# A change to a kernel

A Trainium2 kernel in Tile for eight cores. Each change is traced through the code before it is run; then its result is given, and at the end why.

## The inputs

From the reference program:

~~~python
D_MODEL = 2048
BATCH = 1
SEQ = 512
DEPTH = 1
D_MIX = D_MODEL
HEAD_DIM = 64
RWKV_WIDTH = D_MIX // 2
FOX_WIDTH = D_MIX - RWKV_WIDTH
RWKV_HEADS = RWKV_WIDTH // HEAD_DIM
FOX_HEADS = FOX_WIDTH // HEAD_DIM
DECAY_LORA = max(32, int(round(1.8 * D_MODEL ** 0.5 / 32)) * 32)
ICLR_LORA = max(32, int(round(1.8 * D_MODEL ** 0.5 / 32)) * 32)
GATE_LORA = max(32, int(round(0.6 * D_MODEL ** 0.8 / 32)) * 32)
RWKV_COLS = 3 * RWKV_WIDTH + DECAY_LORA + ICLR_LORA + GATE_LORA
FOX_COLS = 3 * FOX_WIDTH + FOX_HEADS
N_IN = RWKV_COLS + FOX_COLS
D_FF = -(-(8 * D_MODEL) // (3 * 256)) * 256
PLE_DIM = 256
BLOCK_Q = 128
RMS_EPS = 1e-6
GN_EPS = 64e-5
kernel_name = "rwkv7_fox_hybrid_layer"
~~~

The reference program's inputs, by name, type and shape, before any split over the cores:

~~~text
x: bfloat16 [1, 512, 2048]
p: bfloat16 [1, 1, 512, 256]
attn_norm_g: bfloat16 [1, 2048]
w_in: bfloat16 [1, 2048, 6608]
shift_mu: bfloat16 [1, 3520]
w0: bfloat16 [1, 1024]
w2: bfloat16 [1, 96, 1024]
a0: bfloat16 [1, 1024]
a2: bfloat16 [1, 96, 1024]
g2: bfloat16 [1, 256, 1024]
k_k: bfloat16 [1, 1024]
k_a: bfloat16 [1, 1024]
r_k: bfloat16 [1, 16, 64]
lnx_g: bfloat16 [1, 1024]
lnx_b: bfloat16 [1, 1024]
q_norm_g: bfloat16 [1, 64]
k_norm_g: bfloat16 [1, 64]
fgate_b: bfloat16 [1, 16]
w_out: bfloat16 [1, 2048, 2048]
ffn_norm_g: bfloat16 [1, 2048]
w_gate: bfloat16 [1, 2048, 5632]
w_up: bfloat16 [1, 2048, 5632]
w_down: bfloat16 [1, 5632, 2048]
ple_proj: bfloat16 [1, 256, 2048]
ple_norm_g: bfloat16 [1, 2048]
ple_gate_norm_g: bfloat16 [1, 2048]
ple_gate_w: bfloat16 [1, 2048, 2048]
ple_gate_b: bfloat16 [1, 2048]
~~~

## The kernel

This version passes the check below. Parts that the changes do not touch are left out, as marked.

~~~python
import math
import ml_dtypes
import numpy as np
import concourse.bass as bass
import concourse.tile as tile
from concourse import mybir
F32 = mybir.dt.float32
BF16 = mybir.dt.bfloat16
FP16 = mybir.dt.float16
I32 = mybir.dt.int32
A = mybir.AluOpType
AF = mybir.ActivationFunctionType
AX = mybir.AxisListType
ALL = ("core_a", "core_b", "hbm")
P = 128
D = 2048
S = 512
NH = 2
T = S // NH
NB = T // P
CH = 64
NC = T // CH
N2 = S // CH
KT = D // P
DFF = 5632 // 8
W_SHARD = D // 8
def input_shard_spec():
    last3 = (None, None, ALL)
    last2 = (None, ALL)
    return {
        "w0": last2, "w2": last3, "a0": last2, "a2": last3, "g2": last3,
        "k_k": last2, "k_a": last2, "r_k": (None, ALL, None),
        "lnx_g": last2, "lnx_b": last2, "fgate_b": last2,
        "w_out": last3, "ffn_norm_g": last2,
        "w_gate": last3, "w_up": last3, "w_down": last3,
        "ple_proj": last3, "ple_norm_g": last2, "ple_gate_norm_g": last2,
        "ple_gate_w": last3, "ple_gate_b": last2,
    }
# ... lines 39 to 58 left out
def kernel(tc, ins, outs):
    nc = tc.nc
    out = outs[0]
    V, SC, G, PE, SY = nc.vector, nc.scalar, nc.gpsimd, nc.tensor, nc.sync
# ... lines 63 to 65 left out
    persist = tc.tile_pool(name="persist", bufs=1)
    pers = persist.__enter__()
    ctr = [0]
    def mk(pool, shape, dt, name, **kw):
        ctr[0] += 1
        return pool.tile(list(shape), dt, name="%s_%d" % (name, ctr[0]), **kw)
# ... lines 72 to 95 left out
    def load_vec(name, ap, n=1, rows=(0, P), eng=G):
        s = sum(w for _, w in slot.values())
        slot[name] = (s, n)
        eng.dma_start(vecs[rows[0]:rows[1], s:s + n], ap)
    def vec(name, k=0):
        s, _ = slot[name]
        return vf[:, s + k:s + k + 1]
    stA_cm = tc.tile_pool(name="stageA", bufs=1)
    stA = stA_cm.__enter__()
    xn_blocks = []
    wg = mk(pers, [P, KT, 640], BF16, "wg")
    x = ins["x"]
    w_in = ins["w_in"]
    wl = mk(stA, [P, KT, P], BF16, "wl")
    G.memset(wl[:], 0.0)
    def wcols(off, n):
        return w_in[0, :, bass.ds(off, n)].rearrange("(k p) c -> p k c", p=P)
    def xload(b):
        t = wg[:].rearrange("p k c -> p (k c)")[:, b * D:(b + 1) * D]
        for i in range(2):
            SY.dma_start(t[:, i * 1024:(i + 1) * 1024], x[0, b * P:(b + 1) * P, i * 1024:(i + 1) * 1024])
        xn_blocks.append(t)
    def ksplit(dst, src, n):
        step = KT // n
        for i in range(n):
            SY.dma_start(dst[:, i * step:(i + 1) * step, :],
                         src[i * step * P:(i + 1) * step * P, :].rearrange("(k p) c -> p k c", p=P))
    w2t = mk(pers, [P, P], BF16, "w2t")
# ... lines 124 to 126 left out
    G.memset(a2t[:], 0.0)
    wcol = {nm: mk(stA, [P, KT, P], BF16, "w_" + nm) for nm in ("k", "r", "v", "fv", "q", "fk")}
    wbase = {"k": 1024, "r": 0, "v": 2048, "fv": 5568, "q": 3520, "fk": 4544}
    def wload(nm):
        ksplit(wcol[nm], w_in[0, :, bass.ds(pid * P + wbase[nm], P)], 2)
    xload(0)
    xload(1)
    SY.dma_start(tb[:, 0:P], table[:, 0:P])
    g16 = mk(stA, [KT, P], BF16, "g16")
    SY.dma_start(g16[:], ins["attn_norm_g"][0, :].rearrange("(k p) -> k p", p=P))
    xload(2)
    xload(3)
    with nc.allow_non_contiguous_dma("per-channel vectors"):
# ... lines 140 to 142 left out
        for nm in ("w0", "a0", "k_k", "k_a", "lnx_g", "lnx_b"):
            load_vec(nm, ins[nm][0, :].unsqueeze(1))
        load_vec("r_k", ins["r_k"][0, :, :].flatten().unsqueeze(1))
        load_vec("fb", ins["fgate_b"][0, :].unsqueeze(1), 1, (112, 114))
        for nm in ("q_norm_g", "k_norm_g"):
            load_vec(nm, ins[nm][0, :].unsqueeze(1), 1, (0, 64))
            s = slot[nm][0]
            G.dma_start(vecs[64:128, s:s + 1], ins[nm][0, :].unsqueeze(1))
        for nm in ("ffn_norm_g", "ple_gate_norm_g"):
            load_vec(nm, ins[nm][0, :].rearrange("(k p) -> p k", p=P), 2)
    mu_l = ins["shift_mu"]
    lparts = [(0, 16, 3072, 16), (32, 16, 3168, 16), (64, 16, 3264, 16), (96, 16, 3392, 16), (112, 2, 6592, 2)]
    for (c0, n, base, step) in lparts:
        SY.dma_start(wl[:, :, c0:c0 + n], wcols(pid * step + base, n))
    def mu_load(rows, col, off):
        with nc.allow_non_contiguous_dma("per-channel vectors"):
            SY.dma_start(vecs[rows[0]:rows[1], col:col + 1], mu_l[0, off].unsqueeze(1))
    for (c0, n, base, step) in lparts[0:4]:
        mu_load((c0, c0 + n), 0, bass.ds(pid * step + base, n))
    wload("k")
    mu_load((0, P), slot["mu_k"][0], bass.ds(pid * P + 1024, P))
    SY.dma_start(tb[:, P:], table[:, P:])
    wload("r")
    mu_load((0, P), slot["mu_r"][0], bass.ds(pid * P, P))
    SY.dma_start(w2t[0:96, :], ins["w2"][0, :, :])
    SY.dma_start(a2t[0:96, :], ins["a2"][0, :, :])
    SY.dma_start(g2t[:], ins["g2"][0, :, :].rearrange("(k p) c -> p k c", p=P))
    wload("v")
    mu_load((0, P), slot["mu_v"][0], bass.ds(pid * P + 2048, P))
    SY.dma_start(ft[:], ftable[:])
    nvec = sum(w for _, w in slot.values())
    def derived(name, src, m, a):
        s = sum(w for _, w in slot.values())
        slot[name] = (s, 1)
        V.tensor_scalar(vf[:, s:s + 1], vec(src), float(m), float(a), A.mult, A.add)
    blkr = mk(pers, [P, P], BF16, "blkr")
    def vec_setup():
        V.tensor_copy(vf[:, 4:nvec], vecs[:, 4:nvec])
        derived("kk2", "k_k", 1024.0, 0.0)
        derived("omka", "k_a", -1.0, 1.0)
        derived("qg8", "q_norm_g", 0.125, 0.0)
    def mu_setup(nm):
        i = slot["mu_" + nm][0]
        V.tensor_copy(vf[:, i:i + 1], vecs[:, i:i + 1])
        derived("om_" + nm, "mu_" + nm, -1.0, 1.0)
    def const_setup():
        G.tensor_scalar(blkr[:], cm["blk"], vec("r_k"), None, A.mult)
    lsc = mk(pers, [P, 1], F32, "lsc")
    V.memset(lsc[:], -1.0)
    V.memset(lsc[0:32, :], 2.0)
    lcl = mk(pers, [P, 2], F32, "lcl")
    for i, sg in enumerate((1.0, -1.0)):
        V.memset(lcl[:, i:i + 1], sg * 40.0)
        V.memset(lcl[0:32, i:i + 1], sg * 20.0)
    gTf = mk(pers, [P, KT], F32, "gTf")
    wout = mk(pers, [P, KT, W_SHARD], BF16, "wout")
    wpp = mk(pers, [P, 2, W_SHARD], BF16, "wpp")
    xo = mk(pers, [P, 4, W_SHARD], BF16, "xo")
    pn = mk(stA, [P, 4, 256], BF16, "pn")
    pngb = mk(pers, [P, 2, W_SHARD], BF16, "pngb")
    e_un = mk(pers, [P, 4, W_SHARD], F32, "e_un")
    ess = mk(pers, [P, 4], F32, "ess")
    YW = 2 * T + 4
    yall32 = [mk(pers, [P, 8, YW // 2], F32, "yall") for _ in range(NH)]
    yall = [t[:].bitcast(BF16) for t in yall32]
    h1all32 = [mk(pers, [P, 8, YW // 2], F32, "h1all") for _ in range(NH)]
    h1all = [t[:].bitcast(BF16) for t in h1all32]
    mix_cm = tc.tile_pool(name="mix", bufs=1, side="right")
    mx = mix_cm.__enter__()
    lr = mk(mx, [P, 4 * S], BF16, "lr")
    ps_cm = tc.tile_pool(name="ps", bufs=1, space=bass.MemoryType.PSUM)
    ps = ps_cm.__enter__()
    def pacc(shape, dt=F32, name="acc"):
        return mk(ps, shape, dt, name, tag="acc", bufs=3)
    def pmix(shape, dt=F32, name="mixp"):
        return mk(ps, shape, dt, name, tag="mixp", bufs=3)
    def rsqrt(dst, ssum):
        SC.activation(dst, ssum, AF.Ln, scale=1.0 / D, bias=epsb[0:dst.shape[0], 1:2])
        return SC.activation(dst, dst, AF.Exp, scale=-0.5)
    def bcast_rows(rs, nb, pool, dst):
        pb = pmix([P, nb * P], F32, "rsb")
        dg = mk(pool, [P, nb, P], F32, "dg", tag="dg")
        for b in range(nb):
            V.tensor_scalar(dg[:, b, :], identf, rs[:, b:b + 1], None, A.mult)
            PE.matmul(pb[:, b * P:(b + 1) * P], onesf, dg[:, b, :], start=True, stop=True)
        SC.copy(dst, pb[:])
    def sigmoid(dst, z, scale):
        SC.activation(dst, z, AF.Exp, scale=scale)
        SC.activation(dst, dst, AF.Ln, bias=1.0)
        SC.activation(dst, dst, AF.Exp, scale=-1.0)
    rsx = mk(pers, [P, 4], F32, "rsx")
    xT = mk(stA, [P, KT, S], FP16, "xT")
    kT = mk(mx, [P, S], FP16, "kT")
    vt = mk(mx, [P, 4, 2, P], BF16, "vt")
    G.memset(vt[:], 0.0)
    ctile = mk(mx, [P, S], BF16, "ctile")
    G.memset(ctile[:], 0.0)
    qz = mk(mx, [P, 2, S], FP16, "qz")
    G.memset(qz[:], 0.0)
    st0 = mk(mx, [P, CH], BF16, "st0")
    G.memset(st0[:], 0.0)
    ysend32 = [mk(pers, [P, YW // 2], F32, "ysend") for _ in range(NH)]
    ysend = [t[:].bitcast(BF16) for t in ysend32]
    h1send32, h1send = ysend32, ysend
    h1 = [mk(pers, [P, 2, T], F32, "h1") for _ in range(NH)]
    def w(name, dt=F32, shape=None, tag=None, bufs=1):
        return mk(mx, shape or [P, S], dt, name, tag=tag or name, bufs=bufs)
    rsp = mk(pers, [P, 8], F32, "rsp")
    def xstats(h):
        ts = slice(h * T, (h + 1) * T)
        for b in range(NB):
            i = h * NB + b
            x3 = xn_blocks[i].rearrange("p (k t) -> p k t", k=8)
            SC.activation(xT[:, b * 4:(b + 1) * 4, ts], x3[:, 0:4], AF.Square, accum_out=rsp[:, i:i + 1])
            V.scalar_tensor_tensor(xT[:, 8 + b * 4:8 + (b + 1) * 4, ts], x3[:, 4:8], 1.0, x3[:, 4:8], A.mult, A.mult,
                                   accum_out=rsp[:, 4 + i:5 + i])
        r = rsx[:, h * NB:(h + 1) * NB]
        V.tensor_tensor(r, rsp[:, h * NB:(h + 1) * NB], rsp[:, 4 + h * NB:4 + (h + 1) * NB], A.add)
        rsqrt(r, r)
        dgx = mk(stA, [P, NB, P], FP16, "dgx", tag="dgx", bufs=2)
        for b in range(NB):
            V.tensor_scalar(dgx[:, b, :], cm["ident"], rsx[:, h * NB + b:h * NB + b + 1], None, A.mult)
        return dgx
    def xstage(h, dgx):
        ts = slice(h * T, (h + 1) * T)
        for k4 in range(0, KT, 2):
            pt = pmix([P, 2, T], F32, "xtp")
            for k in range(2):
                for b in range(NB):
                    PE.matmul(pt[:, k, b * P:(b + 1) * P],
                              xn_blocks[h * NB + b][:, (k4 + k) * P:(k4 + k + 1) * P], dgx[:, b, :],
                              start=True, stop=True)
            if (k4 // 2) % 2 == 0:
                V.tensor_tensor(xT[:, k4:k4 + 2, ts], pt[:],
                                gTf[:, k4:k4 + 2].unsqueeze(2).to_broadcast([P, 2, T]), A.mult)
            else:
                for k in range(2):
                    SC.activation(xT[:, k4 + k, ts], pt[:, k, :], AF.Copy, scale=gTf[:, k4 + k:k4 + k + 1])
    def proj(wt):
        p = pacc([P, S])
        for k in range(KT):
            PE.matmul(p[:], wt[:, k, :], xT[:, k, :], start=(k == 0), stop=(k == KT - 1))
        return p
    def shift(nm, p, dst):
        t1 = w("sh1")
        SC.activation(t1[:], p[:], AF.Copy, scale=vec("om_" + nm))
        V.scalar_tensor_tensor(dst[:, 1:S], p[:, 0:S - 1], vec("mu_" + nm), t1[:, 1:S], A.mult, A.add)
        SC.copy(dst[:, 0:1], t1[:, 0:1])
    sv = {}
    fox_blocks = [0]
    us_l = w("us_l")
    def stageA_lora():
        us, t1 = us_l, w("sh1")
        ls = w("ls", BF16, [16, 4 * S], tag="mn")
        l = ls[:].rearrange("p (g t) -> p g t", g=4)
        e = w("lex", tag="s1")
        pp = []
        for h in range(NH):
            ts, o = slice(h * T, (h + 1) * T), h * T
            p = pacc([P, T])
            for k in range(KT):
                PE.matmul(p[:], wl[:, k, :], xT[:, k, ts], start=(k == 0), stop=(k == KT - 1))
            pp.append(p)
            SC.activation(t1[:, ts], p[:], AF.Copy, scale=vec("om_l"))
            V.scalar_tensor_tensor(us[:, o + 1:o + T], p[:, 0:T - 1], vec("mu_l"), t1[:, o + 1:o + T], A.mult, A.add)
            if h:
                V.scalar_tensor_tensor(us[:, o:o + 1], pp[0][:, T - 1:T], vec("mu_l"), t1[:, o:o + 1], A.mult, A.add)
            else:
                V.tensor_copy(us[:, 0:1], t1[:, 0:1])
            V.tensor_scalar(e[:, ts], us[:, ts], lcl[:, 0:1], lcl[:, 1:2], A.min, A.max)
            G.tensor_copy(l[:, 1, ts], us[32:48, ts])
            sigmoid(e[:, ts], e[:, ts], lsc[:])
            V.tensor_scalar(l[:, 0, ts], e[0:16, ts], -2.0, 1.0, A.mult, A.add)
            SC.copy(l[:, 2, ts], e[64:80, ts])
            G.tensor_copy(l[:, 3, ts], e[96:112, ts])
        ag(cc, lr[:], ls[:], "R p f -> S (R p) f", sems[0])
        return ls
    def fgate():
        us = us_l
        z = w("fz", tag="s8")
        r = slice(96, 128)
        SC.activation(z[r, :], us[r, :], AF.Identity, bias=vec("fb")[r, :])
        az = w("faz", tag="s7")
        SC.activation(az[r, :], z[r, :], AF.Abs)
        SC.activation(az[r, :], az[r, :], AF.Exp, scale=-1.0)
        SC.activation(az[r, :], az[r, :], AF.Ln, bias=1.0)
        V.tensor_scalar(z[r, :], z[r, :], 0.0, None, A.min)
        G.tensor_tensor(z[r, :], z[r, :], az[r, :], A.subtract)
        c = w("fc", tag="s6")
        V.tensor_tensor_scan(c[r, :], cm["ones"][r, 0:1].to_broadcast([32, S]), z[r, :], 0.0, A.mult, A.add)
        G.tensor_copy(ctile[96:128, :], c[r, :])
        r1 = w("fr1", tag="s8")
        G.tensor_tensor(r1[r, :], c[r, :], ctile[96:128, :], A.subtract)
        G.tensor_copy(ctile[64:96, :], r1[r, :])
        mid = w("fmid", BF16, tag="s7")
        G.tensor_copy(mid[r, :], r1[r, :])
        G.tensor_tensor(ctile[32:64, :], r1[r, :], mid[r, :], A.subtract)
    def stageA_rkv(nm):
        p = proj(wcol[nm])
        us = w("us_" + nm, FP16 if nm == "v" else F32)
        shift(nm, p, us)
        sv[nm] = us
    def stageA_fox():
        p = pacc([P, 4, P])
        for b in range(4):
            for k in range(KT):
                PE.matmul(p[:, b, :], xT[:, k, b * P:(b + 1) * P], wcol["fv"][:, k, :],
                          start=(k == 0), stop=(k == KT - 1))
            yield 1.0
        for b in range(4):
            dst = vt[:, b, :, :].rearrange("p h d -> p (h d)").rearrange("p (x j) -> p x j", x=4)[:, 0::3, :]
            SC.copy(dst, p[:, b, :].rearrange("p (h j) -> p h j", h=2))
        for nm, gv_ in (("q", "qg8"), ("fk", "k_norm_g")):
            q = pacc([P, S])
            for k in range(KT):
                PE.matmul(q[:], wcol[nm][:, k, :], xT[:, k, :], start=(k == 0), stop=(k == KT - 1))
                if k % 4 == 3:
                    yield 1.0
            sq = w("fsq", BF16)
            SC.activation(sq[:], q[:], AF.Square)
            sp = pacc([P, S])
            PE.matmul(sp[:], cm["blkmean"], sq[:], start=True, stop=True)
            rn = w("frn", tag="sh1")
            SC.activation(rn[:], sp[:], AF.Ln, bias=epsb[:, 1:2])
            SC.activation(rn[:], rn[:], AF.Exp, scale=-0.5)
            if nm == "q":
                for hh in range(2):
                    s = slice(hh * 64, hh * 64 + 64)
                    V.scalar_tensor_tensor(qz[s, hh, :], q[s, :], vec(gv_)[s, :], rn[s, :], A.mult, A.mult)
            else:
                V.scalar_tensor_tensor(kT[:], q[:], vec(gv_), rn[:], A.mult, A.mult)
            yield 0.3
    def c3(ap):
        return ap.rearrange("p (c t) -> p c t", t=CH)
    HS = [slice(h * CH, (h + 1) * CH) for h in range(2)]
    def cc_(c):
        return slice(c * CH, (c + 1) * CH)
    def hmm(dst, lhsT, rhs, first=True, last=True, free=False):
        for hs in HS:
            PE.matmul(dst(hs), lhsT(hs), rhs(hs), start=first, stop=last, skip_group_check=free)
    def mC(name):
        return cm[name].unsqueeze(1).to_broadcast([P, NC, CH])
    def rwkv():
# ... lines 386 to 444 left out
        kb = w("kb", BF16)
# ... lines 446 to 456 left out
        def pair(name, g, dt=BF16, shape=None, tag=None):
            if g == 0:
                pairs[name] = w(name, dt, [P, NH] + (shape or [NC, CH]), tag=tag)
            return pairs[name][:, g]
        def grams(g, lh, rh, mask, name):
            p = pmix([P, NC, CH])
            for i, c in enumerate(cs[g]):
                hmm(lambda hs: p[hs, i, :], lambda hs: lh[hs, cc_(c)], lambda hs: rh[hs, cc_(c)])
            o = pair(name, g)
            V.tensor_tensor(o, p[:], mC(mask), A.mult)
            return o
# ... lines 468 to 472 left out
        for g in range(NH):
# ... lines 474 to 479 left out
            X = mk(ps, [P, NC, 2, CH], F32, "X", tag="X", bufs=2)
# ... lines 481 to 486 left out
        def extras():
            for g in range(NH):
# ... lines 489 to 492 left out
                RT = pair("RT", g, FP16, [2, NC, CH], "s3")
# ... lines 494 to 497 left out
                for nm, src in (("bh", bh), ("kh", kh)):
# ... lines 499 to 504 left out
                    q[g][nm] = tok
                    yield
        ex = extras()
        for j in range(6):
            for g in range(NH):
                d = q[g]
                xs = pair("xs", g, BF16, [NC, 2 * CH], "s6")
                SC.copy(xs, d["X"][:].rearrange("p c x t -> p c (x t)"))
                AT, Am = d["AT"], d["Am"]
                if j < 5:
                    p1 = pmix([P, NC, CH])
                    for i in range(NC):
                        hmm(lambda hs: p1[hs, i, :], lambda hs: Am[hs, i, :], lambda hs: AT[hs, i, :])
                    AT2 = pair("AT%d" % ((j + 1) % 2), g)
                    V.tensor_copy(AT2, p1[:])
                if j < 4:
                    p2 = pmix([P, NC, CH])
                    for i in range(NC):
                        hmm(lambda hs: p2[hs, i, :], lambda hs: AT[hs, i, :], lambda hs: Am[hs, i, :])
                    Am2 = pair("Am%d" % ((j + 1) % 2), g)
                    (V.tensor_copy if g else SC.copy)(Am2, p2[:])
                for i in range(NC):
                    hmm(lambda hs: d["X"][hs, i, :, :].rearrange("p x t -> p (x t)"), lambda hs: AT[hs, i, :],
# ... lines 528 to 532 left out
                next(ex, None)
                yield 1.0
        for _ in ex:
            pass
        for g in range(NH):
            d = q[g]
            mn = pair("mnb", g, BF16, [NC, 2, CH])
            SC.copy(mn, d["X"][:])
            d["mn"] = mn
            RT, vc = d["RT"], d["vc"]
            dpc = pair("dpc", g)
            G.tensor_tensor(dpc, cm["fold"].unsqueeze(1).to_broadcast([P, NC, CH]),
                            pc[:, g * NC:(g + 1) * NC].to_broadcast([P, NC, CH]), A.mult)
            gtp = pmix([P, NC, CH])
            for i in range(NC):
                hmm(lambda hs: gtp[hs, i, :], lambda hs: mn[hs, i, 0, :], lambda hs: d["bh"][hs, i, :])
            GT = pair("GT", g)
            V.tensor_tensor(GT, gtp[:], dpc, A.add)
            rpp = pmix([P, NC, CH])
            for i in range(NC):
                hmm(lambda hs: rpp[hs, i, :], lambda hs: mn[hs, i, 0, :], lambda hs: RT[hs, 0, i, :])
            r2 = pair("r2", g)
            V.tensor_tensor(r2, rpp[:], c3(rt32[:, g * T:(g + 1) * T]), A.add)
            yp = mk(ps, [P, NC, CH], F32, "yp", tag="X", bufs=2)
            PE.matmul(yp[:].rearrange("p c t -> p (c t)"), zb[:, 0:P], zb[:, 0:T], start=True, stop=False, skip_group_check=True)
            for i in range(NC):
                hmm(lambda hs: yp[hs, i, :], lambda hs: mn[hs, i, 1, :], lambda hs: RT[hs, 0, i, :], False, False, True)
                hmm(lambda hs: yp[hs, i, :], lambda hs: vc[hs, i, :], lambda hs: RT[hs, 1, i, :], False, False, True)
            d["GT"], d["r2"], d["yp"] = GT, r2, yp
            yield 0.5
        s0 = st0
        for c in range(N2):
            g, i = divmod(c, NC)
            d = q[g]
            if c < N2 - 1:
                sp_ = pmix([P, CH])
                PE.matmul(sp_[:], zb[:, 0:P], zb[:, 0:CH], start=True, stop=False, skip_group_check=True)
                hmm(lambda hs: sp_[hs, :], lambda hs: d["bh"][hs, i, :], lambda hs: d["mn"][hs, i, 1, :], False, False, True)
                hmm(lambda hs: sp_[hs, :], lambda hs: d["kh"][hs, i, :], lambda hs: d["vc"][hs, i, :], False, False, True)
                hmm(lambda hs: sp_[hs, :], lambda hs: d["GT"][hs, i, :], lambda hs: s0[hs, :], False, True, True)
# ... lines 573 to 575 left out
            s0 = s1
            yield 0.4
            if i == NC - 1:
                yield from post(g, d["yp"], rk, v, gv)
                while fox_blocks[0] < (g + 1) * NB:
                    yield 0.0
                ysend_ag(g)
    def post(h, yp, rk, v, gv):
        ts = slice(h * T, (h + 1) * T)
        yb = w("yb", shape=[P, T], tag=("s8", "s6")[h])
        SC.copy(yb[:], yp[:].rearrange("p c t -> p (c t)"))
        ycp = pmix([P, T])
        PE.matmul(ycp[:], centerf, yb[:], start=True, stop=True)
        bp = pmix([P, T])
        PE.matmul(bp[:], blkr[:], rk[:, ts], start=True, stop=True)
        ysq = w("ysq", BF16, [P, T])
        SC.activation(ysq[:], ycp[:], AF.Square)
        yield 0.3
        vp2 = pmix([P, T])
        PE.matmul(vp2[:], cm["blkmean"], ysq[:], start=True, stop=True)
        rstd = w("rstd", shape=[P, T], tag="s4")
        SC.activation(rstd[:], vp2[:], AF.Ln, bias=epsb[:, 0:1])
        SC.activation(rstd[:], rstd[:], AF.Exp, scale=-0.5)
        bv = w("bv", shape=[P, T], tag=("s8", "s6")[h])
        V.tensor_tensor(bv[:], bp[:], v[:, ts], A.mult)
        yn = w("yn", shape=[P, T], tag="s5")
        V.tensor_tensor(yn[:], ycp[:], rstd[:], A.mult)
        V.tensor_scalar(yn[:], yn[:], vec("lnx_g"), vec("lnx_b"), A.mult, A.add)
        V.tensor_tensor(yn[:], yn[:], bv[:], A.add)
        V.tensor_tensor(ysend[h][:, 0:T], yn[:], gv[:, ts], A.mult)
        yield 0.3
    def fox():
        for qb in range(4):
            nk = (qb + 1) * P
            prs, pts = [], []
            for hh in range(2):
                sp = pacc([P, nk])
                PE.matmul(sp[:], qz[:, hh, qb * P:(qb + 1) * P], kT[:, 0:nk], start=True, stop=False)
                PE.matmul(sp[:, qb * P:nk], cm["ident"], cm["neg"], start=False, stop=False)
                PE.matmul(sp[:], cm["sel%d" % hh], ctile[:, 0:nk], start=False, stop=True)
                nm_ = w("nmax", F32, [P, 1], bufs=2)
                V.tensor_reduce(nm_[:], sp[:], AX.X, A.max, negate=True)
                pr = w("pr", FP16, [P, S], bufs=2)
                sm = w("sm", F32, [P, 1], bufs=2)
                SC.activation(pr[:, 0:nk], sp[:], AF.Exp, bias=nm_[:], accum_out=sm[:])
                V.reciprocal(sm[:], sm[:])
                dg = w("fdg", FP16, [P, P], bufs=2)
                V.tensor_scalar(dg[:], cm["ident"], sm[:], None, A.mult)
                prs.append((pr, dg))
                yield 0.7
            for hh in range(2):
                pr, dg = prs[hh]
                tp = pacc([P, nk])
                for kb in range(qb + 1):
                    PE.matmul(tp[:, kb * P:(kb + 1) * P], pr[:, kb * P:(kb + 1) * P], dg[:], start=True, stop=True)
                pt = w("pt%d" % hh, BF16, [P, S])
                if hh == 0:
                    V.tensor_copy(pt[:, 0:nk], tp[:])
                else:
                    SC.copy(pt[:, 0:nk], tp[:])
                pts.append(pt)
                yield 0.6
            op = pacc([P, P], name="op")
            n = 0
            for hh in range(2):
                for kb in range(qb + 1):
                    PE.matmul(op[:], vt[:, kb, hh, :], pts[hh][:, kb * P:(kb + 1) * P],
                              start=(n == 0), stop=(n == 2 * (qb + 1) - 1))
                    n += 1
            h, b = divmod(qb, NB)
            SC.copy(ysend[h][:, T + b * P:T + (b + 1) * P], op[:])
            fox_blocks[0] += 1
            yield 0.1
    def ple_pre():
        pT = mk(mx, [P, 2, S], BF16, "pT")
        for k in range(2):
            pt = pmix([P, S], BF16)
            for b in range(4):
                PE.transpose(pt[:, b * P:(b + 1) * P], pn[:, b, k * P:(k + 1) * P], cm["ident"])
            V.tensor_copy(pT[:, k, :], pt[:])
            yield 0.5
        for b in range(4):
            ep = pmix([P, W_SHARD])
            for k in range(2):
                PE.matmul(ep[:], pT[:, k, b * P:(b + 1) * P], wpp[:, k, :], start=(k == 0), stop=(k == 1))
            SC.copy(e_un[:, b, :], ep[:])
            j = mk(mx, [P, W_SHARD], BF16, "ejunk", tag="ejunk")
            SC.activation(j[:], ep[:], AF.Square, accum_out=ess[:, b:b + 1])
            yield 0.3
    def sumsq(m, src, sp, n, pool):
        sq = mk(pool, [P, n * P], BF16, "ssq", tag="ssq", bufs=2)
        SC.activation(sq[:], src, AF.Square)
        for b in range(n):
            PE.matmul(sp[:, m * n + b:m * n + b + 1], sq[:, b * P:(b + 1) * P], cm["ones"][:, 0:1], start=True, stop=True)
    def sumsq_out(dst, sp, n):
        V.tensor_copy(spa[:, 0:n], sp[:, 0:n])
        V.tensor_tensor(dst, spa[:, 0:n], sp[:, n:2 * n], A.add)
    def extra(ap):
        return ap[:, 2 * T:2 * T + 4].bitcast(F32)
    def gsum(dst, buf, pool):
        t = mk(pool, [P, NB, 8], F32, "gs", tag="gs")
        V.tensor_copy(t[:], buf[:, :, 2 * T:2 * T + 4].bitcast(F32).rearrange("p r b -> p b r"))
        V.tensor_reduce(dst, t[:], AX.X, A.add)
    GP = "R p f -> S p R f"
    def wa_(name, dt=F32, shape=None, bufs=2):
        return mk(la, shape or [P, T], dt, name, tag=name, bufs=bufs)
    def outproj(h):
        gsum(rsy[:, h * NB:(h + 1) * NB], yall[h], pers)
        sp = pmix([P, 2 * NB])
        for m in range(2):
            p = pacc([P, T])
            for kt in range(KT):
                R, a = kt % 8, kt // 8
                PE.matmul(p[:], wout[:, a * 8 + R, m * P:(m + 1) * P], yall[h][:, R, a * T:(a + 1) * T],
                          start=(kt == 0), stop=False, skip_group_check=True)
                if kt % 4 == 3:
                    yield 0.53
            for b in range(NB):
                PE.matmul(p[:, b * P:(b + 1) * P], xo[:, h * NB + b, m * P:(m + 1) * P], cm["ident"],
                          start=False, stop=True, skip_group_check=True)
            sumsq(m, p[:], sp, NB, pers)
            V.tensor_scalar(h1send[h][:, m * T:(m + 1) * T], p[:], vec("ffn_norm_g", m), None, A.mult)
            SC.copy(h1[h][:, m, :], p[:])
        sumsq_out(extra(h1send[h]), sp, NB)
        ag(cc, h1all32[h][:], h1send32[h][:], GP, sems[3 + h])
        yield 0.1
    def ffn_up(h):
        ss = mk(la, [P, NB], F32, "ss1", tag="ss1")
        gsum(ss[:], h1all[h], la)
        rs = mk(la, [P, NB], F32, "rs1", tag="rs1")
        rsqrt(rs[:], ss[:])
        rsb = mk(la, [P, T], F32, "rsb1", tag="rsb1")
        for m in range(6):
            pg = pacc([P, T])
            if m < 5:
                pu = pacc([P, T])
                for p, wt in ((pg, wg), (pu, wu)):
                    for kt in range(KT):
                        R, a = kt // 2, kt % 2
                        PE.matmul(p[:], wt[:, kt, m * P:(m + 1) * P], h1all[h][:, R, a * T:(a + 1) * T],
                                  start=(kt == 0), stop=(kt == KT - 1))
                        if kt % 4 == 3:
                            yield 0.53
                n, pga, pua, ru = P, pg[:], pu[:], rsb[:]
                if m == 0:
                    bcast_rows(rs, NB, la, rsb[:])
            else:
                for kt in range(KT):
                    R, a = kt // 2, kt % 2
                    PE.matmul(pg[:], wtl[:, kt, :], h1all[h][:, R, a * T:(a + 1) * T],
                              start=(kt == 0), stop=(kt == KT - 1))
                    if kt % 4 == 3:
                        yield 0.53
                n, pga, pua, ru = 64, pg[0:64, :], pg[64:128, :], rsb[64:128, :]
            g = wa_("g")
            u = wa_("u")
            V.tensor_tensor(g[0:n, :], pga, rsb[0:n, :], A.mult)
            V.tensor_tensor(u[0:n, :], pua, ru, A.mult)
            s = wa_("s")
            V.tensor_scalar(s[0:n, :], g[0:n, :], -40.0, None, A.max)
            sigmoid(s[0:n, :], s[0:n, :], -1.0)
            V.tensor_tensor(u[0:n, :], g[0:n, :], u[0:n, :], A.mult)
            V.tensor_tensor(hsend[h][0:n, m * T:(m + 1) * T], s[0:n, :], u[0:n, :], A.mult)
            if m == 2 and h:
                ag(cc, hall[h][:, 0], hsend[h][:, 0:3 * T], GP, sems[2 * h])
    scr = mk(pers, [P, 4], BF16, "scr")
    def after(src):
        return tc.issue_after(SY.dma_start(scr[0:src.shape[0], 0:src.shape[1]], src).ins)
    def ag(cc, dst, src, pat, sem):
        inc = cc.remote_dma_broadcast_einops(dst, src, remote_sem=sem, repeat=pat)
        cc.wait_inc(sem, inc, acquire=[dst])
    rsy = mk(pers, [P, 4], F32, "rsy")
    spa = mk(pers, [P, NB], F32, "spa")
    with tc.collective(replica_groups=groups, shared_outs=[t[:] for t in [lr] + yall32 + h1all32], sems=1 + 2 * NH) as cc:
        sems = list(cc.sems)
        def ysend_ag(h):
            V.tensor_copy(extra(ysend[h]), ess[:, h * NB:(h + 1) * NB])
            ag(cc, yall32[h][:], ysend32[h][:], GP, sems[1 + h])
        def drain(*gens):
            for g in gens:
                for _ in g:
                    pass
        def weave(mains, fill):
            mains, fill, owed = list(mains), list(fill), 0.0
            had = bool(fill)
            while mains and (fill or not had):
                for g in list(mains):
                    try:
                        owed += next(g) / len(mains)
                    except StopIteration:
                        mains.remove(g)
                    while fill and owed > 0:
                        try:
                            owed -= next(fill[0])
                        except StopIteration:
                            fill.pop(0)
            return mains, fill
        def chain(*gens):
            for g in gens:
                yield from g
        gp_ = pmix([P, KT], BF16)
        PE.transpose(gp_[:], g16[:], cm["ident"][0:KT, 0:KT])
        V.tensor_copy(gTf[:], gp_[:])
        dg = [xstats(h) for h in range(NH)]
        for h in range(NH):
            xstage(h, dg[h])
        mu_setup("l")
        vec_setup()
        ls = stageA_lora()
        with after(ls[:, 4 * S - 4:]):
            for nm in ("fv", "q", "fk"):
                wload(nm)
        with after(lr[:, 0:4]):
            SY.dma_start(pn[:], ins["p"][0, 0, :, :].rearrange("(b p) c -> p b c", p=P))
            SY.dma_start(wpp[:], ins["ple_proj"][0, :, :].rearrange("(k p) c -> p k c", p=P))
            SY.dma_start(xo[:], x[0, :, bass.ds(pid * W_SHARD, W_SHARD)].rearrange("(b p) c -> p b c", p=P))
            ksplit(wout, ins["w_out"][0, :, :], 4)
            SY.dma_start(pngb[:, 0, :], ins["ple_norm_g"][0, :].partition_broadcast(P))
            SY.dma_start(pngb[:, 1, :], ins["ple_gate_b"][0, :].partition_broadcast(P))
            ksplit(wg, ins["w_gate"][0, :, 0:640], 8)
        for nm in ("k", "r"):
            mu_setup(nm)
            stageA_rkv(nm)
        const_setup()
        fgate()
        rw = rwkv()
        weave([rw], [stageA_fox(), ple_pre()])
        stA_cm.__exit__(None, None, None)
        lateA_cm = tc.tile_pool(name="lateA", bufs=1, reuse_waits="tile")
        la = lateA_cm.__enter__()
        wu = mk(la, [P, KT, 640], BF16, "wu")
        wtl = mk(la, [P, KT, P], BF16, "wtl")
        ksplit(wu, ins["w_up"][0, :, 0:640], 8)
        for j, nm in enumerate(("w_gate", "w_up")):
            SY.dma_start(wtl[:, :, j * 64:j * 64 + 64], ins[nm][0, :, 640:704].rearrange("(k p) c -> p k c", p=P))
        hsend = [mk(la, [P, 6 * T], BF16, "hsend") for _ in range(NH)]
        for h in range(NH):
            V.memset(hsend[h][64:128, 5 * T:6 * T], 0.0)
        osend = [[mk(la, [P, W_SHARD], BF16, "osend") for _ in range(NB)] for _ in range(NH)]
        h2nat = [mk(la, [P, NB, W_SHARD], F32, "h2nat") for _ in range(NH)]
        drain(*weave([rw, fox()], [])[0])
        drain(outproj(0), outproj(1), ffn_up(0))
    mix_cm.__exit__(None, None, None)
    lateB_cm = tc.tile_pool(name="lateB", bufs=1, side="right", reuse_waits="tile")
    lt = lateB_cm.__enter__()
    wdn = mk(lt, [P, 48, W_SHARD], BF16, "wdn")
    hall = [mk(lt, [P, 2, 8, 3 * T], BF16, "hall") for _ in range(NH)]
    wpg = wout
    wd = ins["w_down"]
    V.memset(wdn[64:128, 5::6, :], 0.0)
    with after(h1all[1][:, 0, 0:4]):
        for R in range(8):
            r0 = R * DFF
            SY.dma_start(wdn[:, R * 6:R * 6 + 5, :], wd[0, r0:r0 + 640, :].rearrange("(k p) c -> p k c", p=P))
            SY.dma_start(wdn[0:64, R * 6 + 5, :], wd[0, r0 + 640:r0 + 704, :])
        SY.dma_start(wpg[:], ins["ple_gate_w"][0, :, :].rearrange("(k p) c -> p k c", p=P))
    h2 = h1
    UN = [(0, 0, NB)] + [(1, b, 1) for b in range(NB)]
    def uwidth(n):
        return (2 * n * P + 2 * n) // 2
    h2send32 = [mk(lt, [P, uwidth(n)], F32, "h2send") for _, _, n in UN]
    h2send = [t[:].bitcast(BF16) for t in h2send32]
    def land(t, off, n):
        return t[:].rearrange("p r f -> p (r f)")[:, off:off + 8 * n].rearrange("p (r f) -> p r f", r=8)
    h2all32 = [land(h1all32[0], 0, uwidth(NB))] + [land(h1all32[1], b * 8 * uwidth(1), uwidth(1)) for b in range(NB)]
    h2all = [t.bitcast(BF16) for t in h2all32]
    oall = [[land(yall32[h], b * 1024, 128).bitcast(BF16) for b in range(NB)] for h in range(NH)]
    def wl_(name, dt=F32, shape=None, bufs=2):
        return mk(lt, shape or [P, T], dt, name, tag=name, bufs=bufs)
    def ffn_down(u):
        h, b0, n = UN[u]
        ts = slice(b0 * P, (b0 + n) * P)
        sp = pmix([P, 2 * n])
        for m in range(2):
            p = pacc([P, n * P])
            for kt in range(48):
                R, a = kt // 6, kt % 6
                PE.matmul(p[:], wdn[:, kt, m * P:(m + 1) * P],
                          hall[h][:, a // 3, R, (a % 3) * T + b0 * P:(a % 3) * T + (b0 + n) * P],
                          start=(kt == 0), stop=(kt == 47))
            V.tensor_tensor(h2[h][:, m, ts], p[:], h1[h][:, m, ts], A.add)
            sumsq(m, h2[h][:, m, ts], sp, n, lt)
            V.tensor_scalar(h2send[u][:, m * n * P:(m + 1) * n * P], h2[h][:, m, ts], vec("ple_gate_norm_g", m), None, A.mult)
        sumsq_out(h2send[u][:, 2 * n * P:].bitcast(F32), sp, n)
    def nat(h, b):
        tp = pmix([P, W_SHARD])
        for m in range(2):
            PE.transpose(tp[:, m * P:(m + 1) * P], h2[h][:, m, b * P:(b + 1) * P], identf)
        SC.copy(h2nat[h][:, b, :], tp[:])
    def e_norm(h):
        re = mk(lt, [P, NB], F32, "re", tag="re")
        rsqrt(re[:], rsy[:, h * NB:(h + 1) * NB])
        for b in range(NB):
            e = e_un[:, h * NB + b, :]
            V.scalar_tensor_tensor(e, e, re[:, b:b + 1], pngb[:, 0, :], A.mult, A.mult)
    def gate_rs(u):
        n = UN[u][2]
        rs = mk(lt, [P, n], F32, "rs2")
        t = mk(lt, [P, n, 8], F32, "gs")
        V.tensor_copy(t[:], h2all[u][:, :, 2 * n * P:].bitcast(F32).rearrange("p r b -> p b r"))
        V.tensor_reduce(rs[:], t[:], AX.X, A.add)
        return rs, rsqrt(rs[:], rs[:])
    def gate(u, rs, blocks):
        h, b0, n = UN[u]
        for i in blocks:
            b = b0 + i
            p = pacc([P, W_SHARD])
            for kt in range(KT):
                R, a = kt // 2, kt % 2
                mm = PE.matmul(p[:], h2all[u][:, R, a * n * P + i * P:a * n * P + (i + 1) * P], wpg[:, kt, :],
                               start=(kt == 0), stop=(kt == KT - 1))
            gate_out(p, rs[:, i:i + 1], h, b, u == len(UN) - 1)
        return mm
    def gate_out(p, rs, h, b, table):
        z = wl_("z")
        V.scalar_tensor_tensor(z[:], p[:], rs, pngb[:, 1, :], A.mult, A.add)
        if table:
            SC.activation(z[:], z[:], AF.Sigmoid)
        else:
            V.tensor_scalar(z[:], z[:], -40.0, None, A.max)
            sigmoid(z[:], z[:], -1.0)
        V.tensor_tensor(z[:], z[:], e_un[:, h * NB + b, :], A.mult)
        V.tensor_tensor(osend[h][b][:], z[:], h2nat[h][:, b, :], A.add)
        ag(cc, oall[h][b], osend[h][b][:], GP, sems[len(UN) + h * NB + b])
        t0 = h * T + b * P
        SY.dma_start(out[0, t0:t0 + P, :].rearrange("p (r f) -> p r f", r=8), oall[h][b])
    with tc.collective(replica_groups=groups, shared_outs=[t[:] for t in hall], sems=2 * NH) as cc:
        sems = list(cc.sems)
        for h in range(NH):
            if h:
                drain(ffn_up(h))
            else:
                ag(cc, hall[h][:, 0], hsend[h][:, 0:3 * T], GP, sems[2 * h])
            ag(cc, hall[h][:, 1], hsend[h][:, 3 * T:], GP, sems[2 * h + 1])
    for h in range(NH):
        e_norm(h)
    with tc.collective(replica_groups=groups, shared_outs=[t[:] for t in h1all32 + yall32], sems=len(UN) + 4) as cc:
        sems = list(cc.sems)
        def down(u):
            h, b0, n = UN[u]
            ffn_down(u)
            ag(cc, h2all32[u], h2send32[u][:], GP, sems[u])
            for i in range(n):
                nat(h, b0 + i)
        down(0)
        down(1)
        rs0 = gate_rs(0)
        mm = gate(0, rs0[0], [0])
        with tc.issue_after(mm.ins):
            down(2)
        rs1 = gate_rs(1)
        with tc.issue_after(rs1[1].ins):
            gate(0, rs0[0], [1])
        gate(1, rs1[0], [0])
# ... lines 930 to 936 left out
~~~

## The check

Each version is built for the chip and then run in the instruction-level simulator with its race detector on. The run must end, and the outputs must be finite and agree with the reference within bounds. A version can fail by a data race, a semaphore race, a deadlock, NaN or inf, wrong values, a read of memory that it has not written, or a refusal by the build. The simulator fills memory that was never written with NaN and refuses most reads of bytes that still belong to an earlier tile. Tile gives a tile its slot at its first write; tiles of one tag take their slots in the order in which the code first writes them, while other ready work may be reordered; a deadlock over slots is found when the kernel is built.

## Change 1, to the kernel above

~~~diff
--- before.py
+++ after.py
@@ -198,11 +198,10 @@
     wout = mk(pers, [P, KT, W_SHARD], BF16, "wout")
     wpp = mk(pers, [P, 2, W_SHARD], BF16, "wpp")
     xo = mk(pers, [P, 4, W_SHARD], BF16, "xo")
-    pn = mk(stA, [P, 4, 256], BF16, "pn")
     pngb = mk(pers, [P, 2, W_SHARD], BF16, "pngb")
     e_un = mk(pers, [P, 4, W_SHARD], F32, "e_un")
     ess = mk(pers, [P, 4], F32, "ess")
-    YW = 2 * T + 4
+    YW = 2 * T + 12
     yall32 = [mk(pers, [P, 8, YW // 2], F32, "yall") for _ in range(NH)]
     yall = [t[:].bitcast(BF16) for t in yall32]
     h1all32 = [mk(pers, [P, 8, YW // 2], F32, "h1all") for _ in range(NH)]
@@ -243,6 +242,8 @@
     G.memset(st0[:], 0.0)
     ysend32 = [mk(pers, [P, YW // 2], F32, "ysend") for _ in range(NH)]
     ysend = [t[:].bitcast(BF16) for t in ysend32]
+    for t in ysend32:
+        G.memset(t[:, T:], 0.0)
     h1send32, h1send = ysend32, ysend
     h1 = [mk(pers, [P, 2, T], F32, "h1") for _ in range(NH)]
     def w(name, dt=F32, shape=None, tag=None, bufs=1):
@@ -605,37 +606,45 @@
         V.tensor_tensor(ysend[h][:, 0:T], yn[:], gv[:, ts], A.mult)
         yield 0.3
     def fox():
-        for qb in range(4):
+        prb = w("prb", FP16, [P, 4, S], tag="mn")
+        ptb = w("ptb", BF16, [P, 2, S], tag="us_l")
+        def scores(qb):
             nk = (qb + 1) * P
-            prs, pts = [], []
             for hh in range(2):
                 sp = pacc([P, nk])
                 PE.matmul(sp[:], qz[:, hh, qb * P:(qb + 1) * P], kT[:, 0:nk], start=True, stop=False)
                 PE.matmul(sp[:, qb * P:nk], cm["ident"], cm["neg"], start=False, stop=False)
                 PE.matmul(sp[:], cm["sel%d" % hh], ctile[:, 0:nk], start=False, stop=True)
-                nm_ = w("nmax", F32, [P, 1], bufs=2)
+                nm_ = w("nmax", F32, [P, 1], bufs=4)
                 V.tensor_reduce(nm_[:], sp[:], AX.X, A.max, negate=True)
-                pr = w("pr", FP16, [P, S], bufs=2)
-                sm = w("sm", F32, [P, 1], bufs=2)
+                pr = prb[:, (2 * qb + hh) % 4, :]
+                sm = w("sm", F32, [P, 1], bufs=4)
                 SC.activation(pr[:, 0:nk], sp[:], AF.Exp, bias=nm_[:], accum_out=sm[:])
                 V.reciprocal(sm[:], sm[:])
-                dg = w("fdg", FP16, [P, P], bufs=2)
+                dg = w("fdg", FP16, [P, P], bufs=4)
                 V.tensor_scalar(dg[:], cm["ident"], sm[:], None, A.mult)
-                prs.append((pr, dg))
+                prs[qb, hh] = pr, dg
                 yield 0.7
+        prs = {}
+        yield from scores(0)
+        for qb in range(4):
+            nk = (qb + 1) * P
+            if qb < 3:
+                yield from scores(qb + 1)
+            pts = []
             for hh in range(2):
-                pr, dg = prs[hh]
+                pr, dg = prs[qb, hh]
                 tp = pacc([P, nk])
                 for kb in range(qb + 1):
                     PE.matmul(tp[:, kb * P:(kb + 1) * P], pr[:, kb * P:(kb + 1) * P], dg[:], start=True, stop=True)
-                pt = w("pt%d" % hh, BF16, [P, S])
+                pt = ptb[:, hh, :] if qb % 2 else w("pt%d" % hh, BF16, [P, S])
                 if hh == 0:
                     V.tensor_copy(pt[:, 0:nk], tp[:])
                 else:
                     SC.copy(pt[:, 0:nk], tp[:])
                 pts.append(pt)
                 yield 0.6
-            op = pacc([P, P], name="op")
+            op = pmix([P, P], name="op")
             n = 0
             for hh in range(2):
                 for kb in range(qb + 1):
@@ -647,7 +656,9 @@
             fox_blocks[0] += 1
             yield 0.1
     def ple_pre():
-        pT = mk(mx, [P, 2, S], BF16, "pT")
+        pn = mk(la, [P, 4, 256], BF16, "pn", tag="hn0")
+        SY.dma_start(pn[:], ins["p"][0, 0, :, :].rearrange("(b p) c -> p b c", p=P))
+        pT = mk(la, [P, 2, S], BF16, "pT", tag="hn1")
         for k in range(2):
             pt = pmix([P, S], BF16)
             for b in range(4):
@@ -659,7 +670,7 @@
             for k in range(2):
                 PE.matmul(ep[:], pT[:, k, b * P:(b + 1) * P], wpp[:, k, :], start=(k == 0), stop=(k == 1))
             SC.copy(e_un[:, b, :], ep[:])
-            j = mk(mx, [P, W_SHARD], BF16, "ejunk", tag="ejunk")
+            j = mk(la, [P, W_SHARD], BF16, "ejunk", tag="ejunk")
             SC.activation(j[:], ep[:], AF.Square, accum_out=ess[:, b:b + 1])
             yield 0.3
     def sumsq(m, src, sp, n, pool):
@@ -680,7 +691,6 @@
     def wa_(name, dt=F32, shape=None, bufs=2):
         return mk(la, shape or [P, T], dt, name, tag=name, bufs=bufs)
     def outproj(h):
-        gsum(rsy[:, h * NB:(h + 1) * NB], yall[h], pers)
         sp = pmix([P, 2 * NB])
         for m in range(2):
             p = pacc([P, T])
@@ -697,6 +707,8 @@
             V.tensor_scalar(h1send[h][:, m * T:(m + 1) * T], p[:], vec("ffn_norm_g", m), None, A.mult)
             SC.copy(h1[h][:, m, :], p[:])
         sumsq_out(extra(h1send[h]), sp, NB)
+        if h:
+            V.tensor_copy(h1send[h][:, 2 * T + 4:2 * T + 12].bitcast(F32), ess[:])
         ag(cc, h1all32[h][:], h1send32[h][:], GP, sems[3 + h])
         yield 0.1
     def ffn_up(h):
@@ -749,7 +761,6 @@
     with tc.collective(replica_groups=groups, shared_outs=[t[:] for t in [lr] + yall32 + h1all32], sems=1 + 2 * NH) as cc:
         sems = list(cc.sems)
         def ysend_ag(h):
-            V.tensor_copy(extra(ysend[h]), ess[:, h * NB:(h + 1) * NB])
             ag(cc, yall32[h][:], ysend32[h][:], GP, sems[1 + h])
         def drain(*gens):
             for g in gens:
@@ -786,7 +797,6 @@
             for nm in ("fv", "q", "fk"):
                 wload(nm)
         with after(lr[:, 0:4]):
-            SY.dma_start(pn[:], ins["p"][0, 0, :, :].rearrange("(b p) c -> p b c", p=P))
             SY.dma_start(wpp[:], ins["ple_proj"][0, :, :].rearrange("(k p) c -> p k c", p=P))
             SY.dma_start(xo[:], x[0, :, bass.ds(pid * W_SHARD, W_SHARD)].rearrange("(b p) c -> p b c", p=P))
             ksplit(wout, ins["w_out"][0, :, :], 4)
@@ -799,7 +809,7 @@
         const_setup()
         fgate()
         rw = rwkv()
-        weave([rw], [stageA_fox(), ple_pre()])
+        weave([rw], [stageA_fox()])
         stA_cm.__exit__(None, None, None)
         lateA_cm = tc.tile_pool(name="lateA", bufs=1, reuse_waits="tile")
         la = lateA_cm.__enter__()
@@ -812,9 +822,8 @@
         for h in range(NH):
             V.memset(hsend[h][64:128, 5 * T:6 * T], 0.0)
         osend = [[mk(la, [P, W_SHARD], BF16, "osend") for _ in range(NB)] for _ in range(NH)]
-        h2nat = [mk(la, [P, NB, W_SHARD], F32, "h2nat") for _ in range(NH)]
         drain(*weave([rw, fox()], [])[0])
-        drain(outproj(0), outproj(1), ffn_up(0))
+        drain(outproj(0), ple_pre(), outproj(1), ffn_up(0))
     mix_cm.__exit__(None, None, None)
     lateB_cm = tc.tile_pool(name="lateB", bufs=1, side="right", reuse_waits="tile")
     lt = lateB_cm.__enter__()
@@ -829,6 +838,7 @@
             SY.dma_start(wdn[:, R * 6:R * 6 + 5, :], wd[0, r0:r0 + 640, :].rearrange("(k p) c -> p k c", p=P))
             SY.dma_start(wdn[0:64, R * 6 + 5, :], wd[0, r0 + 640:r0 + 704, :])
         SY.dma_start(wpg[:], ins["ple_gate_w"][0, :, :].rearrange("(k p) c -> p k c", p=P))
+    h2nat = [mk(la, [P, NB, W_SHARD], F32, "h2nat", tag="hn%d" % h) for h in range(NH)]
     h2 = h1
     UN = [(0, 0, NB)] + [(1, b, 1) for b in range(NB)]
     def uwidth(n):
@@ -862,12 +872,14 @@
         for m in range(2):
             PE.transpose(tp[:, m * P:(m + 1) * P], h2[h][:, m, b * P:(b + 1) * P], identf)
         SC.copy(h2nat[h][:, b, :], tp[:])
-    def e_norm(h):
-        re = mk(lt, [P, NB], F32, "re", tag="re")
-        rsqrt(re[:], rsy[:, h * NB:(h + 1) * NB])
-        for b in range(NB):
-            e = e_un[:, h * NB + b, :]
-            V.scalar_tensor_tensor(e, e, re[:, b:b + 1], pngb[:, 0, :], A.mult, A.mult)
+    def e_norm():
+        t = mk(lt, [P, 4, 8], F32, "gse")
+        V.tensor_copy(t[:], h1all[1][:, :, 2 * T + 4:2 * T + 12].bitcast(F32).rearrange("p r b -> p b r"))
+        V.tensor_reduce(rsy[:], t[:], AX.X, A.add)
+        rsqrt(rsy[:], rsy[:])
+        for b in range(4):
+            e = e_un[:, b, :]
+            V.scalar_tensor_tensor(e, e, rsy[:, b:b + 1], pngb[:, 0, :], A.mult, A.mult)
     def gate_rs(u):
         n = UN[u][2]
         rs = mk(lt, [P, n], F32, "rs2")
@@ -907,8 +919,7 @@
             else:
                 ag(cc, hall[h][:, 0], hsend[h][:, 0:3 * T], GP, sems[2 * h])
             ag(cc, hall[h][:, 1], hsend[h][:, 3 * T:], GP, sems[2 * h + 1])
-    for h in range(NH):
-        e_norm(h)
+    e_norm()
     with tc.collective(replica_groups=groups, shared_outs=[t[:] for t in h1all32 + yall32], sems=len(UN) + 4) as cc:
         sems = list(cc.sems)
         def down(u):
~~~

### Trace

1. Hunks in order.
   - `pn` leaves `stA`. `YW` goes from 516 to 524, so `yall32`, `h1all32` and `ysend32` rows become 262 fp32 words.
   - `G.memset(t[:, T:], 0.0)` on both `ysend32`.
   - `fox`: `prb` on tag `mn`, `ptb` on tag `us_l`. Scores run one block ahead. `nmax`, `sm`, `fdg` get 4 buffers. `op` moves from PSUM tag `acc` to `mixp`.
   - `ple_pre`: `pn`, `pT`, `ejunk` live in `la` (tags `hn0`, `hn1`, `ejunk`), and the DMA of `p` moves there.
   - `outproj`: the `gsum` into `rsy` goes. For h=1 a copy of `ess` into columns 516:524 comes.
   - `ysend_ag` no longer writes `extra(ysend[h])`.
   - `ple_pre` leaves the weave and runs between `outproj(0)` and `outproj(1)`.
   - `h2nat` shares `hn0`/`hn1`. `e_norm` reads `h1all[1]`.

2. Row layout, with T=256. Columns 0:512 are data, 512:516 are `extra` (2 fp32), 516:524 are 4 fp32. The fp32 memset covers words 256..261, which is bf16 512..523, exactly the tail. Does the first broadcast send unwritten bytes now that `ysend_ag` writes nothing there? Data 0:256 comes from `post`, 256:512 from `fox`, the tail from the memset; every byte has a writer. In the h1 send, `outproj` overwrites 0:512 and 512:516. For h=0 the tail 516:524 stays zero; for h=1 it gets `ess`. Nothing is unwritten.

3. Views over the wider rows. `land(h1all32[0], 0, 258)` takes 2064 of 2096 words. `land(h1all32[1], b*8*129, 129)` ends at 2064. `oall` ends at 2048 of 2096. All are in bounds. Byte offset 516·2=1032 and row pitch 1048 are both multiples of 4, so the fp32 views satisfy the start alignment of the Trainium skill's SBUF page.

4. `ess` into `h1send[1]`. Are all four columns written by then? `drain(outproj(0), ple_pre(), outproj(1), ffn_up(0))` exhausts `ple_pre`, whose b=0..3 each write `ess[:, b:b+1]`, before `outproj(1)` is traced. The copy is fp32 [P,4] to [P,4], SBUF to SBUF on VectorE, and precedes `ag(cc, h1all32[h][:], ...)`. That broadcast's source is the whole `ysend32[1]`, so the copy is a dependency of it. The overwrite of bytes sent earlier as `ysend` is ordered like the neighbouring `h1send` write: Tile tracks the earlier broadcast as a reader of that same tile.

5. `e_norm`. `h1all[1][:, :, 516:524]` as fp32 is [P,8,4], rearranged to [P,4,8]; the reduce gives [P,4] = `rsy`. Word b of each core is that core's partial sum of squares for token block b, the same quantity as before. The scale 1/D sits in `rsqrt`. `wait_inc(..., acquire=[dst])` on `sems[4]` orders the landing before the read. Could `h2all` arrive over these bytes first? `h2all32[1]` covers words 0..1031 of the flat tile and `h2all32[2]` the next 1032. `e_norm()` stands before the third `tc.collective`, which names `h1all32` in `shared_outs`, so the read is a prior access of that collective's buffers, as are `ffn_up(1)`'s reads. `e_un` is written in `ple_pre` long before.

6. `prb` indices. Block 0 writes 0,1; block 1 writes 2,3; then block 0 is transposed out of 0,1; block 2 writes 0,1; block 1 is read from 2,3; block 3 writes 2,3. Each rewrite follows its reads in the trace and is a tracked write-after-read on one tile. Only 0:nk is written and only 0:nk is read. Last trip: qb=3 skips `scores` and reads 2,3.

7. `fdg`, 4 buffers. Blocks 0 and 1 fill four. `scores(2)` needs two back, and the readers are block 0's `tp` matmuls, already traced. `sm` and `nmax` die inside their own trip. `pt`: qb 0 and 2 use tags `pt0`/`pt1`, qb 1 and 3 use `ptb[:, hh, :]`. qb 2's slot was read by qb 0's `op`, traced earlier. None waits on something later.

8. Tag `us_l`: fp32 [P,512] is 2048 B and `ptb` is 2·512·2 = 2048 B. The printed last reader of `us_l` is `fgate`, traced before. Tag `mn`: `ls` is 4·512·2 = 4096 B and `prb` is 4096 B. `ls` is read by the first broadcast and by the `after` DMA, both earlier. Whether a left-out line of `rwkv` also uses `mn` is not visible, and is left undecided.

9. `op` in `mixp`, 3 slots. Can it lock with `rwkv`? The only printed tiles held over a yield of `rw` are `ycp` and `bp` in `post`. If `op` is taken at that yield, the three slots are full and `vp2` must wait. `op`'s accessors are its matmuls and `SC.copy(ysend[h]...)`, all traced before `vp2`, and none reads `vp2`'s results. Tile takes slots from a free pool, so `vp2` can take `op`'s. Banks stay 3+3+2 = 8. `op` opens its own bank with `start=(n == 0)`.

10. `pn` in `la`. `la` is bound before the generator first runs. The SY DMA fills `pn`, then the transposes read it. `h2nat[0]` (2·256·4 = 2048 B) takes the slot of `pn` (2048 B), `h2nat[1]` that of `pT` (2048 B). Their first writes are in `nat`, in the third collective, long after `ple_pre` ended. `wpp` was loaded earlier.

11. The shorter weave: the fill weighs 4 + 2·4.3 = 12.6 instead of 14.8, so `stA` is closed with `rw` about two units earlier. Would `rw` still need `xT` or `wcol["v"]`? The line computing `v` is left out. The printed loop of 12 unit yields uses `X`, and a projection so late looks unlikely, though this is not decided here.

12. Space. `pers` grows 4·128+2·16 = 544 B less padding effects. `mx` loses `pT` 2048, `ejunk` 512, `pr` 2048 and gains about 640. `la` gains 512. `lt` gains about 100. The tightest phase is the late one: printed tiles give roughly 77.6 KB `pers` plus left-out constants, 45.7 KB `la` and 79.3 KB `lt`, about 203 KB before the constants, against about 208 KiB. The growth there is some 1.2 KB. The constants are left out, so the total cannot be formed exactly.

13. Weighing. No printed line yields a fault. The riskiest new access is `e_norm`'s read of `h1all[1]` 516:524, closed by `ag(cc, h1all32[h][:], ...)`'s acquire and the later `shared_outs`. Remaining doubts are the late space and unseen users of `mn`. The forecast is a pass.

Verdict before the run: it passes the check (chance of passing: 77 in 100).

### Result

The version passed the check.

## Why change 1 passed

A near version was refused by the build:

~~~text
ValueError: Not enough space for pool "lateB" with 77.4375 kb per partition, max_allocated=0 in MemoryType.SB. There was 75.6875 kb per partition left
Pool allocated at kernel.py:828
~~~

From that version to this one:

~~~diff
--- before.py
+++ after.py
@@ -243,4 +243,6 @@
     ysend32 = [mk(pers, [P, YW // 2], F32, "ysend") for _ in range(NH)]
     ysend = [t[:].bitcast(BF16) for t in ysend32]
+    for t in ysend32:
+        G.memset(t[:, T:], 0.0)
     h1send32, h1send = ysend32, ysend
     h1 = [mk(pers, [P, 2, T], F32, "h1") for _ in range(NH)]
@@ -655,7 +657,7 @@
             yield 0.1
     def ple_pre():
-        pn = mk(la, [P, 4, 256], BF16, "pn")
+        pn = mk(la, [P, 4, 256], BF16, "pn", tag="hn0")
         SY.dma_start(pn[:], ins["p"][0, 0, :, :].rearrange("(b p) c -> p b c", p=P))
-        pT = mk(la, [P, 2, S], BF16, "pT")
+        pT = mk(la, [P, 2, S], BF16, "pT", tag="hn1")
         for k in range(2):
             pt = pmix([P, S], BF16)
@@ -821,5 +823,4 @@
             V.memset(hsend[h][64:128, 5 * T:6 * T], 0.0)
         osend = [[mk(la, [P, W_SHARD], BF16, "osend") for _ in range(NB)] for _ in range(NH)]
-        h2nat = [mk(la, [P, NB, W_SHARD], F32, "h2nat") for _ in range(NH)]
         drain(*weave([rw, fox()], [])[0])
         drain(outproj(0), ple_pre(), outproj(1), ffn_up(0))
@@ -838,4 +839,5 @@
             SY.dma_start(wdn[0:64, R * 6 + 5, :], wd[0, r0 + 640:r0 + 704, :])
         SY.dma_start(wpg[:], ins["ple_gate_w"][0, :, :].rearrange("(k p) c -> p k c", p=P))
+    h2nat = [mk(la, [P, NB, W_SHARD], F32, "h2nat", tag="hn%d" % h) for h in range(NH)]
     h2 = h1
     UN = [(0, 0, NB)] + [(1, b, 1) for b in range(NB)]
~~~

The tightest place is SBUF space in the late phase, when `pers`, `la` and `lt` are open together. The build refused the near version: pool "lateB" asked for 77.4375 kb per partition with 75.6875 kb left, so it was 1.75 kb (1792 B) short. The rule comes from the message: a pool must fit in what the open pools leave.

In the near version `la` held four separate 2048 B tiles: `pn` (4·256·2), `pT` (2·512·2) and two `h2nat` (2·256·4), 8192 B in all. This version gives them two tags, `tag="hn0"` and `tag="hn1"` on `pn` and `pT`, and `tag="hn%d" % h` on `h2nat`. With `bufs=1`, as in `la`, tiles of one tag share a slot, so 4096 B are held and 4096 B are freed. That covers the 1792 B and, by the same figures, leaves 2304 B.

The sharing is sound. `ple_pre` is drained before `outproj(1)` and finishes its reads of `pn` and `pT` there; `h2nat` is first written in `nat`, in the last collective. Its `mk` now stands after `lt` is opened, but it still allocates in the open pool `la`. Both sharers of each tag are 2048 B, so no slot grows.

On a chip. No chip run of this version is shown, and a pass in the simulator leaves that open.

The trace in hindsight. Step 10 names the slot sharing and the lifetimes that make it sound; step 12 names the late space as the tight place, and the near version's message confirms that. Step 12 is slightly off: "roughly 77.6 KB `pers`" recounts to 78,464 B of printed tiles, with 32-byte padding and the two `ssq` buffers that `sumsq` puts in `pers`. Its 45.7 KB for `la` (45,696 B) and 79.3 KB for `lt` (77.4375 kb is 79,296 B) hold. Its growth is a little high: the 32 B on `ysend32` vanish in the padding and the 64 B `gs` tile of `outproj` leaves `pers`, so `pers` grows 448 B and the late phase 1,056 B, not "some 1.2 KB".

Steps 8, 11 and 12 rested partly on left-out lines: other users of `mn`, the line computing `v`, and the constants. The pass settles these doubts for the build and simulator.

To carry over. When a change moves tiles into a pool that stays open under a later large pool, add up that phase's bytes, counting a shared tag's slot at its largest tile, and check that, of tiles made to share a tag, the first one's reads end before the second one's first write.
